# A change to a kernel

A Trainium2 kernel in raw Bass. Each change is traced through the code before it is run; then its result is given, and at the end why.

## The inputs

From the reference program:

~~~python
D_MODEL = 1024
BATCH = 1
SEQ = 512
DEPTH = 2
CHUNK = 64
N_META = 16
ROPE_THETA = 500000.0
ROPE_FRACTION = 4
NORM_EPS = 1e-6
HGRN_HEADS = 4
HGRN_HEAD_DIM = 128
HGRN_WIDTH = HGRN_HEADS * HGRN_HEAD_DIM
ATT_HEADS = 8
ATT_KV_HEADS = 2
ATT_HEAD_DIM = 64
ATT_GROUP = ATT_HEADS // ATT_KV_HEADS
ATT_WIDTH = ATT_HEADS * ATT_HEAD_DIM
ATT_KV_WIDTH = ATT_KV_HEADS * ATT_HEAD_DIM
IDX_HEADS = 8
IDX_HEAD_DIM = 32
TOPK_MAX = 256
Q_BLOCK = 128
N_BRANCHES = 2
N_GROUPS = 4
EXPERTS_PER_GROUP = 8
N_EXPERTS = N_GROUPS * EXPERTS_PER_GROUP
EXPERT_TOP_K = 2
EXPERT_FF = D_MODEL // 4
IN_SPLITS = (HGRN_WIDTH, HGRN_WIDTH, HGRN_WIDTH, HGRN_WIDTH,
             ATT_WIDTH, ATT_KV_WIDTH, ATT_KV_WIDTH,
             IDX_HEADS * IDX_HEAD_DIM, IDX_HEAD_DIM, IDX_HEADS,
             D_MODEL, D_MODEL)
IN_WIDTH = sum(IN_SPLITS)
kernel_name = "hybrid_hgrn2_dsa_hiermoe_streaming"
_drawn_inputs = setup_inputs
def setup_inputs(seed: int = 0) -> dict:
    key = jax.random.key(seed)
    ks = jax.random.split(key, 20)
    f32 = jnp.float32
    nrm = lambda k, shape, s: jax.random.normal(k, shape, f32) * s
    D = D_MODEL
    return {
        "x": nrm(ks[0], (BATCH, SEQ, D), 1.0),
        "meta_tokens": nrm(ks[1], (N_META, D), 1.0),
        "mix_norm_g": 1.0 + nrm(ks[2], (DEPTH, D), 0.02),
        "w_in": nrm(ks[3], (DEPTH, D, IN_WIDTH), D ** -0.5),
        "hgrn_lb_logits": nrm(ks[4], (DEPTH, HGRN_WIDTH), 0.5),
        "hgrn_norm_g": 1.0 + nrm(ks[5], (DEPTH, HGRN_WIDTH), 0.02),
        "idx_k_norm_g": 1.0 + nrm(ks[6], (DEPTH, IDX_HEAD_DIM), 0.02),
        "w_branch_hgrn": nrm(ks[7], (DEPTH, HGRN_WIDTH, D), HGRN_WIDTH ** -0.5),
        "w_branch_dsa": nrm(ks[8], (DEPTH, ATT_WIDTH, D), ATT_WIDTH ** -0.5),
        "w_out": nrm(ks[9], (DEPTH, D, D), D ** -0.5),
        "ffn_norm_g": 1.0 + nrm(ks[10], (DEPTH, D), 0.02),
        "router_group_w": nrm(ks[11], (DEPTH, D, N_GROUPS), D ** -0.5),
        "router_group_b": nrm(ks[12], (DEPTH, N_GROUPS), 0.01),
        "router_expert_w": nrm(ks[13], (DEPTH, D, N_EXPERTS), D ** -0.5),
        "router_expert_b": nrm(ks[14], (DEPTH, N_EXPERTS), 0.01),
        "w_expert_gate": nrm(ks[15], (DEPTH, N_EXPERTS, D, EXPERT_FF), D ** -0.5),
        "w_expert_up": nrm(ks[16], (DEPTH, N_EXPERTS, D, EXPERT_FF), D ** -0.5),
        "w_expert_down": nrm(ks[17], (DEPTH, N_EXPERTS, EXPERT_FF, D), EXPERT_FF ** -0.5),
        "final_norm_g": 1.0 + nrm(ks[18], (D,), 0.02),
    }
def setup_inputs(seed=0):
    import zlib
    import numpy as np
    out = dict(_drawn_inputs(seed))
    spreads = {}
    factors = {}
    for name, (base, spread) in spreads.items():
        noise = np.random.default_rng([zlib.crc32(name.encode()), seed]).standard_normal(out[name].shape)
        drawn = base * np.exp(spread * noise) if base else spread * noise
        out[name] = __import__('jax').numpy.asarray(drawn.astype(out[name].dtype))
    for name, factor in factors.items():
        out[name] = (out[name] * factor).astype(out[name].dtype)
    return out
~~~

## The kernel

This version passes the check below. Parts that the changes do not touch are left out, as marked.

~~~python
from contextlib import ExitStack
import concourse.bass as bass
from concourse import mybir
import numpy as np
F32 = mybir.dt.float32
F32R = mybir.dt.float32r
I32 = mybir.dt.int32
U8 = mybir.dt.uint8
ALU = mybir.AluOpType
ACT = mybir.ActivationFunctionType
AX = mybir.AxisListType.X
P = 128
D = 1024
KC = D // P
SEQ, NMETA = 512, 16
LT = SEQ + NMETA
DEPTH = 2
EPS = 1e-6
NT = 5
T0 = [0, 16, 144, 272, 400]
TS = [16, 128, 128, 128, 128]
# ... lines 22 to 26 left out
NG, EPG = 4, 8
NE = NG * EPG
FF = D // 4
SLOTS = 64
XBLK = (2 * LT) // SLOTS
NBLK = NE + XBLK
# ... lines 33 to 43 stand in the diff
              **{("hg", q): ("gb", 4 + q) for q in range(4)}, **{("gb0", q): ("hg", q) for q in range(4)},
              **{("wo0", q): ("gb", q) for q in range(4)},
# ... lines 46 to 56 left out
def index_order():
# ... lines 58 to 66 left out
    for h in range(IH):
        yield ("ix", NT - 1, h)
def level_order():
# ... lines 70 to 75 stand in the diff
        jobs.extend(names)
        return len(jobs) - 1
# ... lines 78 to 86 left out
        last[c] = add(*[(c, j) for j in range(HH)])
# ... lines 88 to 110 left out
    add(*FILL[len(groups):])
# ... lines 112 to 137 stand in the diff
for _s in range(2):
# ... lines 139 to 166 left out
        half = 2 ** (l - 1)
        lv[:, l] = (sb_ // (2 * half) == tb_ // (2 * half)) & (sb_ % (2 * half) < half) & (tb_ % (2 * half) >= half)
    cols = [
        np.eye(P), np.ones((P, P)), (s < t),
        rope(AD), rope(ID),
        np.broadcast_to(np.arange(64.0), (P, 64)), np.broadcast_to(np.arange(NBLK, dtype=float), (P, NBLK)),
        np.broadcast_to(np.arange(NE, dtype=float), (P, NE)),
        np.broadcast_to(np.arange(NG, 0, -1.0), (P, NG)), np.broadcast_to(np.arange(EPG, 0, -1.0), (P, EPG)),
# ... lines 175 to 180 left out
def program(nc, a, out):
    _, sizes, _ = shape_constants()
    with ExitStack() as ctx:
        start = {}
        def sb(name, shape, dt=F32):
            start[name] = -(-nc.sbuf_base // 32) * 32
            return ctx.enter_context(nc.sbuf_tensor(name, shape, dt))
        def rounded(name, over, first, n):
            return nc.alloc_sbuf_tensor_at(name, [P, n], F32R, offset=start[over] + 4 * first)[:, :]
        sem = {n: ctx.enter_context(nc.semaphore(n)) for n in PER}
        for n in ("const_load", "x_load", "init", "lbe", "out_done", "fin_ss", "fin_g", "fin_rms", "fin_y", "settled", "y_init"):
            sem[n] = ctx.enter_context(nc.semaphore(n))
        h = sb("resid", [P, NT, D])
        xnT = sb("xnT", [P, KC, LT])
        gu_ring = sb("gu_ring", [P, 2, 4096])
        dn_ring = sb("dn_ring", [P, 2, 2048])
        r1 = sb("r1", [P, 3 * 2560])
        pr = sb("pr", [P, 4224])
# ... lines 199 to 202 left out
        S0 = sb("S", [P, HH, HD])
        diag = S0[:, :, :].rearrange("p h (j t) -> p h j t", t=BLK)
        ptb = sb("ptb", [P, 2, 1024])
# ... lines 206 to 209 left out
        hq, hk, hb = (r1[:, n * 2560:n * 2560 + HH * LT].rearrange("p (h t) -> p h t", h=HH) for n in range(3))
        mrg = r1[:, 2560:2560 + 8 * LT].rearrange("p (c t) -> p c t", c=8)
# ... lines 212 to 218 stand in the diff
        xgT = r1[:, 4096:4608].rearrange("p (c s) -> p c s", c=KC)
        am = r1[:, 7168:7296].rearrange("p (j s) -> p j s", j=2)
        xn = pr[:, 0:2048].rearrange("p (u n) -> p u n", u=2)
# ... lines 222 to 232 left out
        ybT = r2[:, 4752:4752 + 4 * LT].rearrange("p (c t) -> p c t", c=4)
# ... lines 234 to 240 stand in the diff
            expert0[:, 4096:6144], dn_ring[:, 1, :], dn_ring[:, 0, :], r2[:, 4096:6144])]
        gB = ptb[:, 0, :]
        rel = ptb[:, :, 0:LT]
        S = [S0, ptb[:, 1, 0:HH * HD].rearrange("p (h e) -> p h e", h=HH)]
# ... lines 245 to 249 left out
        ident, ones, tri, rope_a, rope_i, io64, ioblk, ioe, descg, desce, kthr, tokid, reset = (
# ... lines 251 to 257 left out
        ss, rms, rstd = tiny(NT), tiny(NT), tiny(NT)
# ... lines 259 to 266 left out
        eps_t = tiny(1)
# ... lines 268 to 270 left out
        wcomb = tiny(2 * NT).rearrange("p (a i) -> p a i", a=2)
        rto = [2048]
        def rtt(n):
            rto[0] += n
            return pr[:, rto[0] - n:rto[0]]
# ... lines 276 to 283 left out
        eq = rtt(NT * EPG).rearrange("p (i e) -> p i e", i=NT)
        oh = rtt(2 * NT * EPG).rearrange("p (a i e) -> p a i e", a=2, i=NT)
# ... lines 286 to 292 stand in the diff
        nxk = rtt(NE * KMAX).rearrange("p (n k) -> p n k", n=NE)
        nx, inc, off = rtt(NE), rtt(NE), rtt(NE)
        qk_ = rtt(2 * NT * KMAX).rearrange("p (a k) -> p a k", k=KMAX)
        qq, pos, blk, isov, slotf = (rtt(2 * NT) for _ in range(5))
        Bm = ptb[:, 0, 0:2 * NT * NBLK].rearrange("p (a n) -> p a n", n=NBLK)
        Am = ptb[:, 1, 0:2 * NT * SLOTS].rearrange("p (a n) -> p a n", n=SLOTS)
# ... lines 299 to 304 stand in the diff
        xei = sb("xei", [1, XBLK], I32)
# ... lines 306 to 308 left out
        sga = [r2[:, 4224:4224 + LT], r1[:, 6784:6784 + LT]]
# ... lines 310 to 315 stand in the diff
        yl = rounded("y_dsa_low", "r2", 4752, 4 * LT).rearrange("p (c t) -> p c t", c=4)
        ml = rounded("merged_low", "r1", 2560, KC * LT).rearrange("p (c t) -> p c t", c=KC)
# ... lines 318 to 320 left out
        def parts(name):
            slot, nk, nn = CHUNKS.index(name) % 2, 4 if name == "wb" else KC, {"k3": 40, "wb": 1024}.get(name, 512)
            high = {"k3": high_b[:, 4096:], "k1": high_b, "wb": high_b, "wo1": high_b}.get(name, high_a)
            return [x[:, 0:nk * nn].rearrange("p (c n) -> p c n", c=nk) for x in (gu_ring[:, slot, :], high, gu_low[slot])]
        def quarter(name, q):
            n = {"k3": 40, "wb": 2 * P}.get(name, P)
            return slice(q * n, (q + 1) * n)
# ... lines 328 to 332 left out
        def job_slab(job):
            return slab(JOBS[job])
# ... lines 335 to 339 left out
        xrow = nc.dram_tensor("xrow", (LT, D), F32, kind="Internal").ap()
        hrow = nc.dram_tensor("hrow", (LT, D), F32, kind="Internal").ap()
        gates = nc.dram_tensor("gates", (P, 2 * 8, LT), F32, kind="Internal").ap()
        yrow = nc.dram_tensor("yrow", (NBLK * SLOTS, D), F32, kind="Internal").ap()
        def bc(ap, axis, n):
            ap = ap.unsqueeze(axis)
            shape = list(ap.shape)
            shape[axis] = n
            return ap.broadcast_to(shape)
        xslices = [(0, 0, NMETA, "meta", 0)] + [(i, 0, TS[i], "x", T0[i] - NMETA) for i in range(1, NT)]
        block = ctx.enter_context(nc.Block())
        def settle(eng):
            eng.sem_inc(sem["settled"], 1)
        @block.sync
        def _(sp):
# ... lines 355 to 359 left out
                sp.dma_start(h[r:r + n, i, :], s).then_inc(sem["x_load"], 16)
            w_in = a["w_in"].rearrange("(l p c) n -> l p c n", l=DEPTH, p=P)
            with sp.Fori(0, DEPTH) as L:
                def at(name, k):
                    return sem[name], L * PER[name] + (START.get(name, 0) + k)
# ... lines 365 to 391 left out
                def load_gate_up(e, b):
                    for m, name in enumerate(("w_expert_gate", "w_expert_up")):
                        sp.dma_start(wgu[b][:, m, :, :],
                                     a[name][bass.ds((L * NE + e) * D, D), :].rearrange("(p c) f -> p c f", p=P)).then_inc(
                                         sem[f"wg{b}"], 16)
                def load_down(e, b):
                    sp.dma_start(wdn[b],
# ... lines 399 to 404 stand in the diff
                            settle(sp)
# ... lines 406 to 422 left out
                            sem["rw_load"], 16)
                        sp.wait_ge(*at("h_out", 16 * NT))
                        for i in range(NT):
                            sp.dma_start(h[0:TS[i], i, :], hrow[T0[i]:T0[i] + TS[i], :]).then_inc(sem["h_in"], 16)
# ... lines 427 to 459 left out
        def _(pe):
            mm, tr = nc.tensor.matmul, nc.tensor.transpose
            pe.wait_ge(sem["const_load"], 48)
            pe.wait_ge(sem["init"], INITS)
            with pe.Fori(0, DEPTH) as L:
                def at(name, k):
                    return sem[name], L * PER[name] + (START.get(name, 0) + k)
                def take(job):
                    n = JOBS[job]
                    pe.wait_ge(*at(f"free{n % 4}", n // 4))
                    return job_slab(job)
                def freed(job):
                    pe.wait_ge(*at(f"free{JOBS[job] % 4}", JOBS[job] // 4 + 1))
                def chunk(name):
# ... lines 474 to 491 stand in the diff
                    for i in tiles:
                        s = take((*job, i))
                        settle(pe)
                        for c in range(KC):
                            for k, (x, w) in enumerate(((xh, wh), (xh, wl), (x_low, wh))):
                                last = mm(s[0:TS[i], 0:n], x[:, c, T0[i]:T0[i] + TS[i]], w[:, c, :],
                                          start=c == 0 and k == 0, stop=c == KC - 1 and k == 2)
                        last.then_inc(sem["pe_done"], 1)
# ... lines 500 to 505 left out
                    last.then_inc(sem["pe_done"], 1)
                def project(name, key, j0, n, q0=0):
                    _, wh, wl = parts(name)
                    for j in range(q0, q0 + n):
# ... lines 510 to 513 left out
                        for lo, hi in ((0, LT // 2), (LT // 2, LT)):
                            for c in range(KC):
                                for k, (w, x) in enumerate(((wh, xh), (wh, xl), (wl, xh))):
# ... lines 517 to 523 stand in the diff
                s = take(("k3t", 0))
# ... lines 525 to 529 left out
                last.then_inc(sem["pe_done"], 1)
# ... lines 531 to 539 left out
                    tr(s[:, 256:256 + n], ikdup[0:n, i, :, :].rearrange("p r d -> p (r d)"), idn).then_inc(sem["pe_done"], 1)
# ... lines 541 to 550 left out
                    last.then_inc(sem["pe_done"], 1)
# ... lines 552 to 558 left out
                    last.then_inc(sem["pe_done"], 1)
# ... lines 560 to 582 left out
                    last.then_inc(sem["pe_done"], 1)
# ... lines 584 to 614 left out
                    last.then_inc(sem["pe_done"], 1)
# ... lines 616 to 621 left out
                    last.then_inc(sem["pe_done"], 1)
# ... lines 623 to 635 left out
                    last.then_inc(sem["pe_done"], 1)
# ... lines 637 to 652 left out
                    last.then_inc(sem["pe_done"], 1)
# ... lines 654 to 671 left out
                        last.then_inc(sem["pe_done"], 1)
# ... lines 673 to 687 left out
                        last.then_inc(sem["pe_done"], 1)
# ... lines 689 to 698 left out
                    last.then_inc(sem["pe_done"], 1)
# ... lines 700 to 704 left out
                for c in range(8):
# ... lines 706 to 709 left out
                    for lo, hi in ((0, LT // 2), (LT // 2, LT)):
                        for j in range(4):
                            for k, (w, y) in enumerate(((wh, yh), (wh, yl), (wl, yh))):
# ... lines 713 to 721 stand in the diff
                    freed(("xt2", i))
                    for c in range(KC):
# ... lines 724 to 743 stand in the diff
                def transposes(e, u):
# ... lines 745 to 766 left out
                    last.then_inc(sem["ft_done"], 1)
# ... lines 768 to 776 left out
                    last.then_inc(sem["d_done"], 1)
# ... lines 778 to 827 left out
        def _(dve):
            V = nc.vector
            tt, ts, stt = V.tensor_tensor, V.tensor_scalar, V.scalar_tensor_tensor
            V.memset(r1[:, 0:2560], 0.0).then_inc(sem["init"], 1)
            V.memset(small[:, :], 1.0).then_inc(sem["init"], 1)
            V.memset(sc[:, :, :], 0.0).then_inc(sem["init"], 1)
            for name in START:
                dve.sem_inc(sem[name], START[name])
            dve.wait_ge(sem["const_load"], 48)
            V.tensor_copy(lvm[:, :, :].rearrange("p l t -> p (l t)"), dn_ring[:, 0, 0:INNER * BLK]).then_inc(sem["init"], 1)
            dve.wait_ge(sem["init"], INITS)
            V.memset(lb, 0.0).then_inc(sem["init"], 1)
            tt(lb1, lbl[:, 0, :], lbl[:, 1, :], ALU.subtract).then_inc(sem["init"], 1)
            dve.wait_ge(sem["lbe"], 1)
            V.tensor_scalar_add(lb1, lb1, 1.0).then_inc(sem["init"], 1)
            dve.wait_ge(sem["init"], INITS + 3)
            V.reciprocal(lb1, lb1).then_inc(sem["init"], 1)
            dve.wait_ge(sem["init"], INITS + 4)
            with dve.Fori(0, DEPTH) as L:
                n_ = [0]
                def at(name, k):
                    return sem[name], L * PER[name] + (START.get(name, 0) + k)
# ... lines 850 to 855 left out
                def link(ins):
                    after(chained(ins))
                def done(job):
                    dve.wait_ge(*at("pe_done", JOBS[job] + 1))
                def free(job):
# ... lines 861 to 881 stand in the diff
                settle(dve)
                for i in range(NT):
                    dve.wait_ge(*at("xh_ready", i + 1))
                    cols = slice(T0[i], T0[i] + TS[i])
                    tt(xl[:, :, cols], job_slab(("xt", i)).rearrange("p (c t) -> p c t", c=KC)[:, :, 0:TS[i]],
                       xh[:, :, cols].bitcast(F32), ALU.subtract).then_inc(*free(("xt", i)))
# ... lines 888 to 898 left out
                V.tensor_reduce(kss, ikq, AX, ALU.add).then_inc(sem["ksq_ready"], 1)
# ... lines 900 to 972 left out
                def take_level(p, l):
# ... lines 974 to 985 left out
                    else:
                        half = 2 ** (l - 1)
                        for r in range(0, P, 2 * half):
                            last = V.tensor_copy(AT[r:r + half, hs, 1:, r + half:r + 2 * half],
                                                 s[r:r + half, 0:2 * (NT - 1) * half].rearrange("p (h j t) -> p h j t", h=2, t=half))
# ... lines 991 to 996 stand in the diff
                    for i in range(1, NT):
# ... lines 998 to 1058 left out
                last.then_inc(sem["at_full"], 1)
# ... lines 1060 to 1118 left out
                    tt(ml[:, c, :], mrg[:, c, :], xh[:, c, :].bitcast(F32), ALU.subtract).then_inc(sem["ml_ready"], 1)
                freed(("wa", 7))
                for c in range(8):
# ... lines 1122 to 1125 left out
                    tt(x, wide(("wb", c)), x, ALU.mult).then_inc(*free(("wb", c)))
                    freed(("wb", c))
# ... lines 1128 to 1148 stand in the diff
                link(V.tensor_reduce(gmax, lgg, AX, ALU.max))
                tt(ge, lgg, bc(gmax, 2, NG), ALU.subtract).then_inc(sem["rt_ready"], 1)
# ... lines 1151 to 1162 left out
                tt(dd, m12[:, 1], m12[:, 0], ALU.subtract).then_inc(sem["rt_ready"], 1)
                first_of(ls2, m12[:, 1], oh[:, 1], desce, EPG, eq)
                for c in range(2):
# ... lines 1166 to 1172 stand in the diff
                link(V.reciprocal(wcomb[:, 0], gs))
# ... lines 1174 to 1200 left out
                link(tt(blk, o_, qq, ALU.add))
# ... lines 1202 to 1212 stand in the diff
                link(V.tensor_reduce(xef, xcm, AX, ALU.add))
# ... lines 1214 to 1216 left out
                V.tensor_copy(idx[:, :], job_slab(("slot",))[0:SLOTS, 0:NBLK]).then_inc(*free(("slot",)))
# ... lines 1218 to 1226 left out
                        sem["am_done"], 1)
# ... lines 1228 to 1243 left out
                    dve.sem_inc(sem["ov_am"], XBLK)
# ... lines 1245 to 1254 stand in the diff
            dve.wait_ge(sem["fin_g"], 16)
            V.reciprocal(rstd, rms).then_inc(sem["fin_rms"], 1)
            dve.wait_ge(sem["fin_rms"], 2)
            for i in range(NT):
                n = TS[i]
                stt(h[0:n, i, :], h[0:n, i, :], rstd[0:n, i:i + 1], gB[0:n, :], ALU.mult, ALU.mult).then_inc(sem["fin_y"], 1)
# ... lines 1261 to 1266 stand in the diff
            with act.Fori(0, DEPTH) as L:
                n_ = [0]
                def at(name, k):
                    return sem[name], L * PER[name] + (START.get(name, 0) + k)
                def link(ins):
                    n_[0] += 1
                    ins.then_inc(sem["act"], 1)
                    act.wait_ge(*at("act", n_[0]))
                def done(job):
                    act.wait_ge(*at("pe_done", JOBS[job] + 1))
                def free(job):
# ... lines 1278 to 1294 stand in the diff
                    if (name, q) in HIGH_AFTER:
                        done(HIGH_AFTER[name, q])
                    settle(act)
                    w, high, _ = parts(name)
                    cols = quarter(name, q)
                    A(high[:, :, cols], w[:, :, cols], ACT.Copy).then_inc(sem["part_high"], 1)
                act.wait_ge(*at("d_done", 0))
                act.dma_start(ik_g, a["idx_k_norm_g"][bass.ds(L, 1), :].broadcast_to([P, ID])).then_inc(sem["par_load"], 16)
                act.dma_start(rb, a["router_b"][bass.ds(L, 1), :].broadcast_to([P, 36])).then_inc(sem["par_load"], 16)
# ... lines 1304 to 1310 stand in the diff
                      ACT.Copy).then_inc(sem["xh_ready"], 1)
# ... lines 1312 to 1314 left out
                for name, c0, n in (("k3", 1024, 40), ("k2", 512, 512), ("k1", 0, 512)):
                    if name == "k3":
                        done(("k3", 0))
                        A(k3f[0:40, :], wide(("k3", 0))[0:40, :], ACT.Copy).then_inc(*free(("k3", 0)))
# ... lines 1319 to 1479 left out
                            A(yh[:, c, :], ybT[:, c, :], ACT.Copy).then_inc(sem["yh_ready"], 1)
# ... lines 1481 to 1488 left out
                for c in range(2, 4):
                    A(yh[:, c, :], ybT[:, c, :], ACT.Copy).then_inc(sem["yh_ready"], 1)
                for q in range(4):
                    high_part("wo0", q)
                for c in range(8):
                    act.wait_ge(*at("mg_ready", c + 1))
# ... lines 1495 to 1507 stand in the diff
                A(ed, dd, ACT.Exp).then_inc(sem["rt_exp"], 1)
                def gate_up_out(e, u):
                    act.wait_ge(*at("g_done", e + 1))
                    act.wait_ge(*at("ft_done", e - 1))
                    A(guo[:, u, :], slab(1)[:, u * 512:u * 512 + FF], ACT.Copy).then_inc(sem["ge_done"], 1)
                def silu(e, u):
                    act.wait_ge(*at("ft_done", e + 1))
                    act.wait_ge(*at("am_done", e - 1))
                    A(sg[:, u, :].rearrange("p (j s) -> p j s", j=2), halves(u)[:, :, 0:SLOTS], ACT.Silu).then_inc(sem["si_done"], 1)
# ... lines 1517 to 1520 left out
                    A(ysb[:, u, :], slab(2)[:, u * 512:(u + 1) * 512], ACT.Copy).then_inc(sem["y_done"], 1)
# ... lines 1522 to 1560 left out
            act.wait_ge(sem["d_done"], DEPTH * PER["d_done"] + START["d_done"])
# ... lines 1562 to 1564 left out
                act.wait_ge(sem["cb_done"], (DEPTH - 1) * PER["cb_done"] + START["cb_done"] + 2 * (i + 1))
# ... lines 1566 to 1573 left out
        def _(pool):
            G = nc.gpsimd
            for r in (pr[:, :], ptb[:, :, :], AT[:, :, :, :], vA[:, :, :], S0[:, :, :]):
                G.memset(r, 0.0).then_inc(sem["init"], 1)
            pool.wait_ge(sem["init"], INITS - 1)
            G.memset(eps_t, EPS).then_inc(sem["init"], 1)
            pool.wait_ge(sem["x_load"], 16 * len(xslices))
            with pool.Fori(0, DEPTH) as L:
                def at(name, k):
                    return sem[name], L * PER[name] + (START.get(name, 0) + k)
                def low_part(name, q):
                    pool.wait_ge(*at("part_high", UNITS[name, q] + 1))
# ... lines 1586 to 1601 stand in the diff
                        G.memset(S0[:, :, :], 0.0).then_inc(sem["at_clear"], 1)
                pool.wait_ge(*at("at_clear", 1))
# ... lines 1604 to 1614 left out
                for hd in range(HH):
                    pool.wait_ge(*at(*freed_at(("ot", NT - 1))))
                    q_ = hq[:, hd, :]
# ... lines 1618 to 1630 stand in the diff
                settle(pool)
                for e in range(NE):
                    pool.wait_ge(*at("t_done", e - 1))
                    settle(pool)
                    pool.indirect_dma_start(xg[0:SLOTS, e % 2, :], None, xrow, bass.IndirectOffsetOnAxis(ap=idx[:, e:e + 1], axis=0)).then_inc(
# ... lines 1636 to 1664 left out
                pool.wait_ge(sem["ov_yd"], L * (16 * XBLK) + 16 * XBLK)
# ... lines 1666 to 1679 stand in the diff
    import concourse.bacc as bacc
    from concourse.bass_utils import run_bass_kernel_spmd
    consts, _, lvm = shape_constants()
    arrays = dict(
# ... lines 1684 to 1688 left out
        ffn_norm_g=ffn_norm_g, router_w=np.concatenate([router_group_w, router_expert_w], -1).reshape(DEPTH * D, NG + NE),
# ... lines 1690 to 1699 left out
~~~

## The check

Each version is built for the chip and then run in the instruction-level simulator with its race detector on. The run must end, and the outputs must be finite and agree with the reference within bounds. A version can fail by a data race, a semaphore race, a deadlock, NaN or inf, wrong values, a read of memory that it has not written, or a refusal by the build. The simulator fills memory that was never written with NaN and refuses most reads of bytes that still belong to an earlier tile.

## Change 1, to the kernel above

~~~diff
--- before.py
+++ after.py
@@ -33,11 +33,16 @@
 KMAX = LT // SLOTS
 REPL, HIDDEN, SENT, NEG = -3e38, -2e38, 3e38, -1e30
 SCALAR_MIN = -3e38
-INITS = 10
+INITS = 12
 C_HQ, C_HF, C_HI, C_HG, C_AQ, C_AK, C_IK, C_GA, C_GB = 0, 512, 1024, 1536, 2048, 2560, 3072, 3112, 4136
 CHUNKS = ["k3", "k2", "k1", "hi", "hf", "hq", "ga0", "ga1", "gb1", "hg", "gb0", "wa", "wb", "wo0", "wo1"]
 SPLIT = ["k3", "k2", "k1", "hi", "hf", "hq", "ga0", "ga1", "gb1", "hg", "gb0", "wb", "wo0", "wo1"]
 UNITS = {u: n for n, u in enumerate((c, q) for c in SPLIT for q in range(1 if c == "k3" else 4))}
+VSPLIT = ("k3", "k2", "hf", "wo0", "wo1")
+LOW = {}
+for _c, _q in UNITS:
+    _e = "v" if _c in VSPLIT else "p"
+    LOW[_c, _q] = ("low_" + _e, 1 + len([u for u in LOW.values() if u[0] == "low_" + _e]))
 HIGH_AFTER = {**{("hi", q): ("k2", NT - 1) for q in range(4)}, **{("hf", q): ("hi", NT - 1) for q in range(4)},
               **{("hq", q): ("hf", q) for q in range(4)}, **{("ga0", q): ("hq", q) for q in range(4)},
               **{("ga1", q): ("ga", q) for q in range(4)}, **{("gb1", q): ("ga", 4 + q) for q in range(4)},
@@ -70,6 +75,21 @@
     for m in range(HP * LEVELS):
         yield ("lv", m // LEVELS, m % LEVELS)
 FILL = GATES[SLOT3:] + [("wa", c) for c in range(8)]
+def output_order():
+    done = []
+    for half, i in [(0, 0), (0, 1), (0, 2), (0, 3), (1, 0), (1, 1), (1, 2), (1, 3), (0, 4), (1, 4)]:
+        yield ("wo", half, i)
+        if half == 0 and i < 4:
+            continue
+        done.append((half, i))
+        k = len(done) - 2
+        if k >= 1:
+            yield ("ro", k - 1)
+        if k >= 0:
+            yield ("xt2", k)
+    yield ("ro", NT - 2)
+    yield ("xt2", NT - 1)
+    yield ("ro", NT - 1)
 def plan_jobs():
     jobs, last = [], {}
     def add(*names):
@@ -112,26 +132,22 @@
     for c, key in (("ga0", ("ga", 3)), ("ga1", ("ga", 7)), ("gb0", ("gb", 3)), ("gb1", ("gb", 7)), ("hi", ("hi", NT - 1)), ("hg", ("hg", 3)), ("wa", ("wa", 7))):
         last[c] = jobs.index(key)
     last["wb"] = add(*[("wb", c) for c in range(8)])
-    last["wo0"] = add(*[("wo", 0, i) for i in range(NT)])
-    last["wo1"] = add(*[("wo", 1, i) for i in range(NT)])
-    add(("xt2", 0), ("xt2", 1))
-    for i in range(2, NT):
-        add(("ro", i - 2), ("xt2", i))
-    last["ro"] = add(("ro", NT - 2), ("ro", NT - 1))
+    last["ro"] = add(*output_order())
+    last["wo0"], last["wo1"] = (jobs.index(("wo", half, NT - 1)) for half in range(2))
     add(("rank",), ("slot",))
     return {j: n for n, j in enumerate(jobs)}, last
 JOBS, LAST = plan_jobs()
 NJ = len(JOBS)
 PER_SLAB = [len([n for n in JOBS.values() if n % 4 == s]) for s in range(4)]
-DVE_OPS, ACT_OPS = 270, 14
+DVE_OPS, ACT_OPS = 279, 14
 PER = dict(
-    pe_done=NJ, dve=DVE_OPS, act=ACT_OPS, ss_ready=0, rms_ready=2, xn_ready=2 * NT, ksq_ready=1,
+    pe_done=NJ, dve=DVE_OPS, act=ACT_OPS, ss_ready=0, rms_ready=2 * NT, xn_ready=2 * NT, ksq_ready=1,
     kn_ready=1, rope_i=1, rope_a=1, gs0=48, gs1=48, gs2=32, gs3=64, ga_in0=64, ga_in1=64, gb_in=16, rs_ready=1, e_ready=HH, lnf_ready=HH, k_ready=HH, hk_ready=HH, f_done=HH, rel_used=32, d_ready=STEPS + HP, ex_ready=STEPS + 2 * HP, qe_ready=STEPS,
     qb_ready=HP, kw_ready=HP, sq_ready=HH, ya_ready=1, mx_ready=40, p_ready=40, pn_ready=40, pt_used=20, mg_ready=8,
     xw0=48, xw1=32, rt_ready=2, rt_exp=2, c_ready=1, ab_ready=1, idx_ready=1, base_ready=1, sidx_ready=1,
     g_load=32, par_load=48, lb_ready=1, lb_ln=1, xg0=16 * NE // 2, xg1=16 * NE // 2, t_done=NE, x_ready=NE, g_done=NE,
-    ge_done=NE, ft_done=NE, si_done=NE, am_done=NE, d_done=NE, y_done=NE, yd0=32 * NE // 2, yd1=32 * NE // 2, rw_load=16, at_clear=1, at_full=1, yg0=48, yg1=48, yg2=32, yg3=32, cb_done=2 * NT, r1_clear=1,
-    part_high=len(UNITS), part_low=len(UNITS), xh_ready=NT, mh_ready=8, ml_ready=8, yh_ready=4, yl_ready=4, h_out=16 * NT, h_in=16 * NT,
+    ge_done=NE, ft_done=NE, si_done=NE, am_done=NE, d_done=NE, y_done=NE, yd0=32 * NE // 2, yd1=32 * NE // 2, rw_load=16, at_clear=1, at_full=1, **{f"yg{k}": 16 for k in range(2 * NT)}, cb_done=2 * NT, r1_clear=1,
+    part_high=len(UNITS), **{e: len([u for u in LOW.values() if u[0] == e]) for e in ("low_v", "low_p")}, xh_ready=NT, mh_ready=8, ml_ready=8, yh_ready=4, yl_ready=4, h_out=16 * NT, h_in=16 * NT,
 )
 for _s in range(4):
     PER[f"free{_s}"] = PER_SLAB[_s]
@@ -212,7 +228,6 @@
         xg = r1[:, 0:2048].rearrange("p (u n) -> p u n", u=2)
         ysb = r1[:, 2048:3072].rearrange("p (u n) -> p u n", u=2)
         yov = r1[:, 2048:3072]
-        yg = r1[:, 0:4096].rearrange("p (u n) -> p u n", u=4)
         xT = r1[:, 4096:5120].rearrange("p (u c s) -> p u c s", u=2, c=KC)
         guo = r1[:, 6144:6656].rearrange("p (u n) -> p u n", u=2)
         act_ = r1[:, 7168:7424].rearrange("p (u j s) -> p u j s", u=2, j=2)
@@ -234,7 +249,9 @@
         ovw = r2[:, 0:6144]
         sg = r2[:, 6144:6400].rearrange("p (u n) -> p u n", u=2)
         gu_low = [rounded(f"gate_up_low{u}", "gu_ring", 4096 * u, 4096) for u in range(2)]
+        yg = [r1[:, k * D:(k + 1) * D] for k in range(4)]
         expert0 = nc.alloc_sbuf_tensor_at("expert0", [P, 6144], F32, offset=start["AT"])[:, :]
+        yg += [expert0[:, k * D:(k + 1) * D] for k in range(6)]
         wgu = [x.rearrange("p (m c f) -> p m c f", m=2, c=KC) for x in (
             expert0[:, 0:4096], gu_ring[:, 1, :], gu_ring[:, 0, :], r2[:, 0:4096])]
         wdn = [x.rearrange("p (j n) -> p j n", j=2) for x in (
@@ -286,7 +303,9 @@
         dd = rtt(NT)
         ed = rtt(NT)
         CC = rtt(2 * NT * NE).rearrange("p (a i n) -> p a i n", a=2, i=NT)
+        rtt(-rto[0] % 8)
         Cs = rtt(NT * NE).rearrange("p (i n) -> p i n", i=NT)
+        rt_cs = rto[0]
         tmpC = rtt(2 * NT * NE).rearrange("p (a i n) -> p a i n", a=2, i=NT)
         rk = rtt(6 * NE).rearrange("p (i n) -> p i n", i=6)
         rsel, esel, osel = (rtt(2 * NT).rearrange("p (a i) -> p a i", a=2) for _ in range(3))
@@ -299,6 +318,7 @@
         xef = rtt(XBLK)
         xcm = r1[:, 5632:5632 + XBLK * NE].rearrange("p (x n) -> p x n", n=NE)
         lbl = sb("lbl", [P, 2, HH])
+        counters = sb("counters", [P, 2, P], F32R)
         sidx = sb("sidx", [P, 2 * NT], I32)
         idx = sb("idx", [SLOTS, NBLK], I32)
         stage = sb("stage", [SLOTS, 1], I32)
@@ -310,6 +330,9 @@
         gate_ring = r2[:, 3168:3168 + 3 * LT].rearrange("p (u t) -> p u t", u=3)
         def gate_row(n):
             return gate_ring[:, n % 3, :] if n < 8 else sgb[:, n - 4, :] if n < SLOT3 else osq[:, n - SLOT3, :]
+        Csr = rounded("chosen_r", "pr", rt_cs - NT * NE, NT * NE).rearrange("p (i n) -> p i n", i=NT)
+        Bmr = rounded("block_r", "ptb", 0, 2 * NT * NBLK).rearrange("p (a n) -> p a n", n=NBLK)
+        Amr = rounded("slot_r", "ptb", 1024, 2 * NT * SLOTS).rearrange("p (a n) -> p a n", n=SLOTS)
         xh = rounded("x_high", "xnT", 0, KC * LT).rearrange("p (c t) -> p c t", c=KC)
         xl = rounded("x_low", "resid", 0, KC * LT).rearrange("p (c t) -> p c t", c=KC)
         yh = rounded("y_dsa_high", "sc", 0, 4 * LT).rearrange("p (c t) -> p c t", c=4)
@@ -399,6 +422,11 @@
                                  a["w_expert_down"][bass.ds((L * NE + e) * FF, FF), :].rearrange("(j p) n -> p j n", p=P)).then_inc(
                                      sem[f"wd{b}"], 16)
                 for n, name in enumerate(CHUNKS):
+                    if name == "k1":
+                        for i in range(NT):
+                            sp.wait_ge(*at("cb_done", 2 * (i + 1) - 2 * NT))
+                            settle(sp)
+                            sp.dma_start(hrow[T0[i]:T0[i] + TS[i], :], h[0:TS[i], i, :]).then_inc(sem["h_out"], 16)
                     if name == "wb":
                         for s_ in range(3):
                             sp.wait_ge(*at(f"gs{s_}", PER[f"gs{s_}"]))
@@ -474,18 +502,15 @@
                     n = CHUNKS.index(name)
                     pe.wait_ge(*at(f"gu{n % 2}", 16 * (n // 2 + 1)))
                     return gu_ring[:, n % 2, :]
-                def norm_transposes(job, k0, then=None):
-                    for i in range(NT):
-                        if then and i >= 2:
-                            then(i - 2)
-                        s = take((job, i))
-                        pe.wait_ge(*at("xn_ready", k0 + i + 1))
-                        settle(pe)
-                        for c in range(KC):
-                            last = tr(s[:, c * P:c * P + TS[i]], xn[0:TS[i], i % 2, c:D:KC], ident[0:TS[i], 0:TS[i]])
-                        last.then_inc(sem["pe_done"], 1)
+                def norm_transposes(job, k0, i):
+                    s = take((job, i))
+                    pe.wait_ge(*at("xn_ready", k0 + i + 1))
+                    settle(pe)
+                    for c in range(KC):
+                        last = tr(s[:, c * P:c * P + TS[i]], xn[0:TS[i], i % 2, c:D:KC], ident[0:TS[i], 0:TS[i]])
+                    last.then_inc(sem["pe_done"], 1)
                 def low_parts(name, q):
-                    pe.wait_ge(*at("part_low", UNITS[name, q] + 1))
+                    pe.wait_ge(*at(*LOW[name, q]))
                 def token_major(name, n, x_low, job, tiles=range(NT)):
                     low_parts(name, 3)
                     _, wh, wl = parts(name)
@@ -517,7 +542,8 @@
                                     last = mm(o[:, lo:hi], w[:, c, quarter(name, j)], x[:, c, lo:hi],
                                               start=c == 0 and k == 0, stop=c == KC - 1 and k == 2)
                         last.then_inc(sem["pe_done"], 1)
-                norm_transposes("xt", 0)
+                for i in range(NT):
+                    norm_transposes("xt", 0, i)
                 freed(("xt", NT - 1))
                 project("k3", "k3", 0, 1)
                 token_major("k2", 512, xl, ("k2",))
@@ -713,9 +739,6 @@
                                 last = mm(o[:, lo:hi], w[:, j, c * P:(c + 1) * P], y[:, j, lo:hi],
                                           start=j == 0 and k == 0, stop=j == 3 and k == 2)
                     last.then_inc(sem["pe_done"], 1)
-                for half in range(2):
-                    pe.wait_ge(*at("ml_ready", 8))
-                    token_major(f"wo{half}", 512, ml, ("wo", half))
                 def router(i):
                     s = take(("ro", i))
                     settle(pe)
@@ -724,20 +747,25 @@
                         last = mm(s[0:TS[i], 0:36], xnT[:, c, T0[i]:T0[i] + TS[i]], rw[:, c, :], start=c == 0, stop=c == KC - 1)
                     last.then_inc(sem["pe_done"], 1)
                 pe.wait_ge(*at("rw_load", 16))
-                norm_transposes("xt2", NT, router)
-                router(NT - 2)
-                router(NT - 1)
+                pe.wait_ge(*at("ml_ready", 8))
+                for job in output_order():
+                    if job[0] == "wo":
+                        token_major(f"wo{job[1]}", 512, ml, ("wo", job[1]), (job[2],))
+                    elif job[0] == "xt2":
+                        norm_transposes("xt2", NT, job[1])
+                    else:
+                        router(job[1])
                 s = take(("rank",))
                 pe.wait_ge(*at("c_ready", 1))
-                for m, lhs in enumerate((tri, ones)):
+                for m in range(2):
                     for k in range(NT):
-                        last = mm(s[:, (m * NT + k) * NE:(m * NT + k + 1) * NE], lhs[0:TS[k], :], Cs[0:TS[k], k, :],
+                        last = mm(s[:, (m * NT + k) * NE:(m * NT + k + 1) * NE], counters[0:TS[k], m, :], Csr[0:TS[k], k, :],
                                   start=True, stop=True)
                 last.then_inc(sem["pe_done"], 1)
                 s = take(("slot",))
                 pe.wait_ge(*at("ab_ready", 1))
                 for n in range(2 * NT):
-                    last = mm(s[0:SLOTS, 0:NBLK], Am[0:TS[n % NT], n, :], Bm[0:TS[n % NT], n, :], start=n == 0, stop=n == 2 * NT - 1)
+                    last = mm(s[0:SLOTS, 0:NBLK], Amr[0:TS[n % NT], n, :], Bmr[0:TS[n % NT], n, :], start=n == 0, stop=n == 2 * NT - 1)
                 last.then_inc(sem["pe_done"], 1)
                 for s_ in range(4):
                     pe.wait_ge(*at(f"free{s_}", PER_SLAB[s_]))
@@ -861,21 +889,27 @@
                     return sem[f"free{JOBS[job] % 4}"], 1
                 def freed(job):
                     dve.wait_ge(*at(f"free{JOBS[job] % 4}", JOBS[job] // 4 + 1))
-                def norm_rows(k0, then=None):
-                    dve.wait_ge(*at("rms_ready", 1 + (k0 > 0)))
+                def low_part(name, q):
+                    dve.wait_ge(*at("part_high", UNITS[name, q] + 1))
+                    w, high, low = parts(name)
+                    cols = quarter(name, q)
+                    tt(low[:, :, cols], w[:, :, cols], high[:, :, cols].bitcast(F32), ALU.subtract).then_inc(sem["low_v"], 1)
+                def norm_row(k0, i):
+                    dve.wait_ge(*at("rms_ready", k0 + i + 1))
                     dve.wait_ge(*at("g_load", 16 * (1 + (k0 > 0))))
-                    link(V.reciprocal(rstd, rms))
-                    for i in range(NT):
-                        n = TS[i]
-                        if i >= 2:
-                            done(("xt2" if k0 else "xt", i - 2))
-                            if k0:
-                                dve.wait_ge(*at(f"xw{i % 2}", 16 * (i // 2)))
-                        stt(xn[0:n, i % 2, :], h[0:n, i, :], rstd[0:n, i:i + 1], gB[0:n, :], ALU.mult, ALU.mult).then_inc(
-                            sem["xn_ready"], 1)
-                        if then and i >= 2:
-                            then(i - 2)
-                norm_rows(0)
+                    link(V.reciprocal(rstd[:, i:i + 1], rms[:, i:i + 1]))
+                    n = TS[i]
+                    if i >= 2:
+                        done(("xt2" if k0 else "xt", i - 2))
+                        if k0:
+                            dve.wait_ge(*at(f"xw{i % 2}", 16 * (i // 2)))
+                    stt(xn[0:n, i % 2, :], h[0:n, i, :], rstd[0:n, i:i + 1], gB[0:n, :], ALU.mult, ALU.mult).then_inc(
+                        sem["xn_ready"], 1)
+                low_part("k3", 0)
+                for i in range(NT):
+                    norm_row(0, i)
+                    if i < 4:
+                        low_part("k2", i)
                 V.memset(sc[:, 0, 4:4 + W[0]], 0.0)
                 dve.wait_ge(*at("xn_ready", NT))
                 dve.wait_ge(*at("h_out", 16 * NT))
@@ -991,6 +1025,8 @@
                     last.then_inc(*free(("lv", p, l)))
                 for i in range(1, NT):
                     for hd in range(IH):
+                        if i == NT - 1 and hd % 2 == 0:
+                            low_part("hf", hd // 2)
                         index_score(i, hd)
                 cur, rounds = {}, (TOPK + 4) // 8
                 def select(r):
@@ -1128,21 +1164,27 @@
                     tt(mrg[:, c, :], mrg[:, c, :], x, ALU.add).then_inc(sem["mg_ready"], 1)
                     if c > 0:
                         merged_low(c - 1)
+                    if c % 2:
+                        low_part("wo0", c // 2)
                 merged_low(7)
                 dve.wait_ge(*at("h_in", 16 * NT))
                 settle(dve)
-                for half in range(2):
-                    for i in range(NT):
-                        n = TS[i]
-                        done(("wo", half, i))
-                        o = h[0:n, i, half * 512:(half + 1) * 512]
-                        tt(o, job_slab(("wo", half, i))[0:n, 0:512], o, ALU.add).then_inc(*free(("wo", half, i)))
                 def logits(i):
                     done(("ro", i))
                     tt(lg[0:TS[i], i, :], job_slab(("ro", i))[0:TS[i], 0:36], rb[0:TS[i], :], ALU.add).then_inc(*free(("ro", i)))
-                norm_rows(NT, logits)
-                logits(NT - 2)
-                logits(NT - 1)
+                for job in output_order():
+                    i = job[-1]
+                    if job[0] == "wo":
+                        n, half = TS[i], job[1]
+                        done(job)
+                        o = h[0:n, i, half * 512:(half + 1) * 512]
+                        tt(o, job_slab(job)[0:n, 0:512], o, ALU.add).then_inc(*free(job))
+                        if half == 0 and i < 4:
+                            low_part("wo1", i)
+                    elif job[0] == "xt2":
+                        norm_row(NT, i)
+                    else:
+                        logits(i)
                 for i in range(NT):
                     freed(("ro", i))
                 lgg, lge = lg[:, :, 0:NG], lg[:, :, NG:].rearrange("p i (g e) -> p i g e", g=NG)
@@ -1166,7 +1208,7 @@
                     for g in range(NG):
                         last = tt(CC[:, c].rearrange("p i (g e) -> p i g e", g=NG)[:, :, g, :], bc(goh[:, :, g], 2, EPG), oh[:, c], ALU.mult)
                 link(last)
-                tt(Cs, CC[:, 0], CC[:, 1], ALU.add).then_inc(sem["c_ready"], 1)
+                tt(Csr, CC[:, 0], CC[:, 1], ALU.add).then_inc(sem["c_ready"], 1)
                 dve.wait_ge(*at("rt_exp", 2))
                 link(V.tensor_reduce(gs, ge, AX, ALU.add))
                 link(stt(gs, ed, 1.0, gs, ALU.add, ALU.mult))
@@ -1202,11 +1244,12 @@
                 link(stt(blk, blk, float(NE - 1), e_, ALU.add, ALU.subtract))
                 link(tt(blk, blk, isov, ALU.mult))
                 link(tt(blk, blk, e_, ALU.add))
-                tt(Am, bc(io64, 1, 2 * NT), bc(pos, 2, SLOTS), ALU.is_equal)
+                tt(Amr, bc(io64, 1, 2 * NT), bc(pos, 2, SLOTS), ALU.is_equal)
                 link(tt(Bm, bc(ioblk, 1, 2 * NT), bc(blk, 2, NBLK), ALU.is_equal))
                 bm4 = Bm.rearrange("p (c i) n -> p c i n", c=2)
-                tt(bm4[:, 0], bm4[:, 0], bc(tokid, 2, NBLK), ALU.mult)
-                tt(bm4[:, 1], bm4[:, 1], bc(tokid, 2, NBLK), ALU.mult).then_inc(sem["ab_ready"], 1)
+                bmr4 = Bmr.rearrange("p (c i) n -> p c i n", c=2)
+                tt(bmr4[:, 0], bm4[:, 0], bc(tokid, 2, NBLK), ALU.mult)
+                tt(bmr4[:, 1], bm4[:, 1], bc(tokid, 2, NBLK), ALU.mult).then_inc(sem["ab_ready"], 1)
                 link(stt(slotf, blk, float(SLOTS), pos, ALU.mult, ALU.add))
                 V.tensor_copy(sidx[:, :], slotf).then_inc(sem["sidx_ready"], 1)
                 link(tt(xcm, bc(inc, 1, XBLK), bc(ioblk[:, 0:XBLK], 2, NE), ALU.is_le))
@@ -1245,10 +1288,10 @@
                 for k in range(2 * NT):
                     i, c = k // 2, k % 2
                     n = TS[i]
-                    dve.wait_ge(*at(f"yg{k % 4}", 16 * (k // 4 + 1)))
+                    dve.wait_ge(*at(f"yg{k}", 16))
                     if c:
                         dve.wait_ge(*at("cb_done", k))
-                    stt(h[0:n, i, :], yg[0:n, k % 4, :], wcomb[0:n, c, i:i + 1], h[0:n, i, :], ALU.mult, ALU.add).then_inc(
+                    stt(h[0:n, i, :], yg[k][0:n, :], wcomb[0:n, c, i:i + 1], h[0:n, i, :], ALU.mult, ALU.add).then_inc(
                         sem["cb_done"], 1)
                 assert n_[0] == PER["dve"], n_[0]
             dve.wait_ge(sem["fin_rms"], 1)
@@ -1261,6 +1304,9 @@
         @block.scalar
         def _(act):
             A = nc.scalar.activation
+            act.wait_ge(sem["const_load"], 48)
+            for m, x in enumerate((tri, ones)):
+                A(counters[:, m, :], x, ACT.Copy).then_inc(sem["init"], 1)
             act.wait_ge(sem["init"], INITS + 2)
             A(lb1, lb1, ACT.Exp).then_inc(sem["lbe"], 1)
             act.wait_ge(sem["x_load"], 16 * len(xslices))
@@ -1278,17 +1324,12 @@
                     return sem[f"free{JOBS[job] % 4}"], 1
                 def freed(job):
                     act.wait_ge(*at(f"free{JOBS[job] % 4}", JOBS[job] // 4 + 1))
-                def row_rms(weight):
+                def load_scale(weight):
                     act.dma_start(gB, a[weight][bass.ds(L, 1), :].broadcast_to([P, D])).then_inc(sem["g_load"], 16)
-                    for i in range(NT):
-                        if weight == "ffn_norm_g":
-                            freed(("wo", 0, i))
-                            freed(("wo", 1, i))
-                        else:
-                            act.wait_ge(*at("cb_done", 2 * (i + 1) - 2 * NT))
-                        n = TS[i]
-                        link(A(pr[0:n, 2048:3072], h[0:n, i, :], ACT.Square, accum_out=ss[0:n, i:i + 1]))
-                    A(rms, ss, ACT.Sqrt, scale=1.0 / D, bias=eps_t).then_inc(sem["rms_ready"], 1)
+                def row_rms(i):
+                    n = TS[i]
+                    link(A(pr[0:n, 2048:3072], h[0:n, i, :], ACT.Square, accum_out=ss[0:n, i:i + 1]))
+                    A(rms[:, i:i + 1], ss[:, i:i + 1], ACT.Sqrt, scale=1.0 / D, bias=eps_t).then_inc(sem["rms_ready"], 1)
                 def high_part(name, q):
                     n = CHUNKS.index(name)
                     act.wait_ge(*at(f"gu{n % 2}", 16 * (n // 2 + 1)))
@@ -1304,7 +1345,10 @@
                 act.dma_start(hn_g, a["hgrn_norm_g"][bass.ds(L * P, P), :]).then_inc(sem["par_load"], 16)
                 for name, q in (("k3", 0), ("k2", 0), ("k2", 1), ("k2", 2), ("k2", 3)):
                     high_part(name, q)
-                row_rms("mix_norm_g")
+                load_scale("mix_norm_g")
+                for i in range(NT):
+                    act.wait_ge(*at("cb_done", 2 * (i + 1) - 2 * NT))
+                    row_rms(i)
                 for i in range(NT):
                     done(("xt", i))
                     A(xh[:, :, T0[i]:T0[i] + TS[i]], job_slab(("xt", i)).rearrange("p (c t) -> p c t", c=KC)[:, :, 0:TS[i]],
@@ -1495,13 +1539,19 @@
                     A(xh[:, c, :], mrg[:, c, :], ACT.Copy).then_inc(sem["mh_ready"], 1)
                 for q in range(4):
                     high_part("wo1", q)
-                row_rms("ffn_norm_g")
-                for i in range(NT):
-                    act.wait_ge(*at("xn_ready", NT + i + 1))
-                    act.dma_start(xrow[T0[i]:T0[i] + TS[i], :], xn[0:TS[i], i % 2, :]).then_inc(sem[f"xw{i % 2}"], 16)
-                    done(("xt2", i))
-                    A(xnT[:, :, T0[i]:T0[i] + TS[i]], job_slab(("xt2", i)).rearrange("p (c t) -> p c t", c=KC)[:, :, 0:TS[i]],
-                      ACT.Copy).then_inc(*free(("xt2", i)))
+                load_scale("ffn_norm_g")
+                for job in output_order():
+                    i = job[-1]
+                    if job[0] == "wo" and (job[1] == 1):
+                        freed(("wo", 0, i))
+                        freed(("wo", 1, i))
+                        row_rms(i)
+                    elif job[0] == "xt2":
+                        act.wait_ge(*at("xn_ready", NT + i + 1))
+                        act.dma_start(xrow[T0[i]:T0[i] + TS[i], :], xn[0:TS[i], i % 2, :]).then_inc(sem[f"xw{i % 2}"], 16)
+                        done(("xt2", i))
+                        A(xnT[:, :, T0[i]:T0[i] + TS[i]], job_slab(("xt2", i)).rearrange("p (c t) -> p c t", c=KC)[:, :, 0:TS[i]],
+                          ACT.Copy).then_inc(*free(("xt2", i)))
                 act.wait_ge(*at("rt_ready", 1))
                 A(ge, ge, ACT.Exp).then_inc(sem["rt_exp"], 1)
                 act.wait_ge(*at("rt_ready", 2))
@@ -1586,16 +1636,13 @@
                     w, high, low = parts(name)
                     cols = quarter(name, q)
                     G.tensor_tensor(low[:, :, cols], w[:, :, cols], high[:, :, cols].bitcast(F32), ALU.subtract).then_inc(
-                        sem["part_low"], 1)
-                for i in range(NT):
-                    pool.wait_ge(*at("cb_done", 2 * (i + 1) - 2 * NT))
-                    settle(pool)
-                    pool.dma_start(hrow[T0[i]:T0[i] + TS[i], :], h[0:TS[i], i, :]).then_inc(sem["h_out"], 16)
+                        sem["low_p"], 1)
                 for name in SPLIT[:SPLIT.index("gb1")]:
-                    for q in range(1 if name == "k3" else 4):
-                        low_part(name, q)
+                    for q in range(4):
+                        if name not in VSPLIT:
+                            low_part(name, q)
                     if name == "k2":
-                        pool.wait_ge(*at("d_done", 0))
+                        pool.wait_ge(*at("cb_done", 0))
                         settle(pool)
                         G.memset(r1[:, 0:NT * 1064], 0.0).then_inc(sem["r1_clear"], 1)
                         G.memset(AT[:, :, :, :], 0.0)
@@ -1618,13 +1665,12 @@
                     G.tensor_tensor(osq[:, hd, :], q_, q_, ALU.mult).then_inc(sem["sq_ready"], 1)
                 for q in range(2, 4):
                     low_part("gb0", q)
-                for name in SPLIT[SPLIT.index("wb"):]:
-                    for q in range(4):
-                        if name == "wb" and q in (1, 2):
-                            for c in ((0, 1) if q == 1 else (2, 3)):
-                                pool.wait_ge(*at("yh_ready", c + 1))
-                                G.tensor_tensor(yl[:, c, :], ybT[:, c, :], yh[:, c, :].bitcast(F32), ALU.subtract).then_inc(sem["yl_ready"], 1)
-                        low_part(name, q)
+                for q in range(4):
+                    if q in (1, 2):
+                        for c in ((0, 1) if q == 1 else (2, 3)):
+                            pool.wait_ge(*at("yh_ready", c + 1))
+                            G.tensor_tensor(yl[:, c, :], ybT[:, c, :], yh[:, c, :].bitcast(F32), ALU.subtract).then_inc(sem["yl_ready"], 1)
+                    low_part("wb", q)
                 pool.wait_ge(*at("xw0", 48))
                 pool.wait_ge(*at("xw1", 32))
                 pool.wait_ge(*at(*freed_at(("slot",))))
@@ -1666,14 +1712,11 @@
                 pool.wait_ge(*at("sidx_ready", 1))
                 settle(pool)
                 for k in range(2 * NT):
-                    if k >= 4:
-                        pool.wait_ge(*at("cb_done", k - 3))
-                        settle(pool)
                     i, c = k // 2, k % 2
                     n = TS[i]
-                    pool.indirect_dma_start(yg[0:n, k % 4, :], None, yrow,
+                    pool.indirect_dma_start(yg[k][0:n, :], None, yrow,
                                             bass.IndirectOffsetOnAxis(ap=sidx[0:n, c * NT + i:c * NT + i + 1], axis=0)).then_inc(
-                                                sem[f"yg{k % 4}"], 16)
+                                                sem[f"yg{k}"], 16)
 def kernel(x, meta_tokens, mix_norm_g, w_in, hgrn_lb_logits, hgrn_norm_g, idx_k_norm_g, w_branch_hgrn,
            w_branch_dsa, w_out, ffn_norm_g, router_group_w, router_group_b, router_expert_w, router_expert_b,
            w_expert_gate, w_expert_up, w_expert_down, final_norm_g):
~~~

### Trace

1. The diff, in order.
- Constants: INITS 10→12; `VSPLIT` and `LOW` split `part_low` into `low_v`/`low_p`.
- `output_order()` is a new generator that drives `plan_jobs`, PE, DVE and ACT.
- DVE_OPS 270→279; `rms_ready` 2→10; `yg0..yg9` of 16 each.
- `yg` becomes four buffers in r1 and six in `expert0`.
- pr gets alignment padding; `counters` is a new F32R tensor, and `Csr`, `Bmr`, `Amr` are new F32R views.
- SP takes the hrow stores from pool, ahead of chunk k1.
- PE: per-tile `norm_transposes`, interleaved tail, F32R rank and slot matmuls.
- DVE: `low_part`, `norm_row`, interleaved tail, rounded writes, ten yg waits.
- ACT: counters copies, `load_scale`, per-tile `row_rms`, interleaved tail.
- Pool: fewer low parts, `cb_done` wait, gathers without back-pressure.

2. `INITS`. DVE gives 3 memsets and the lvm copy (4), pool 5 memsets, ACT now 2: 11, so `pool.wait_ge(sem["init"], INITS - 1)` waits for exactly 11, and the eps memset makes 12. DVE then adds its next two, for ACT's 14. ACT increments after `const_load` and before its own wait on 14. No circle here.

3. `LOW`. For VSPLIT: k3 gives 1, k2 gives 2..5, hf 6..9, wo0 10..13, wo1 14..17. DVE issues k3, k2 interleaved, hf in the i=4 index loop, wo0 at odd c, wo1 in the tail: the same order. Pool's names keep SPLIT order. The counts agree with `PER`.

4. `output_order()` by hand, with `done` starting empty. The entries (0,0)..(0,3) yield wo and hit `continue`.
- (1,0): length 1, k=-1, nothing.
- (1,1): length 2, k=0, yields xt2 0.
- (1,2): k=1, yields ro 0, xt2 1.
- (1,3): k=2, yields ro 1, xt2 2.
- (0,4): the test `half == 0 and i < 4` is false, so it is appended: k=3, yields ro 2, xt2 3.
- (1,4): k=4, yields ro 3, xt2 4.
- After the loop: `yield ("ro", NT - 2)` is ro 3, `yield ("xt2", NT - 1)` is xt2 4, then ro 4.

So ro 3 and xt2 4 come out twice. Also, xt2 3 follows only (0,4), which needs just tile 3's norm; that placement is harmless.

5. Does anything remove the duplicates? `jobs.extend(names)` keeps them, and `{j: n for n, j in enumerate(jobs)}` keeps the last index. Let w be the index of ("wo",1,4). The list continues w+1 ro 3, w+2 xt2 4, w+3 ro 3, w+4 xt2 4, w+5 ro 4. Hence `JOBS[("ro",3)]` = w+3 and `JOBS[("xt2",4)]` = w+4. `NJ = len(JOBS)` is two short of the list.

6. Does the build refuse that? `assert n_[0] == PER["dve"]`: two `norm_rows` links went away; `norm_row` links 5 times for the first norm, and 6 times in the tail because xt2 4 repeats. 270 - 2 + 11 = 279, which matches `DVE_OPS`. The other `link` calls in the diff are unchanged. The assert holds and confirms six tail calls.

7. Follow the three engines in layer 0 at the tail. Each earlier job posts `pe_done` once, so after wo(1,4) PE has posted w+1.
- PE, first ro 3: `take(("ro",3))` uses slab (w+3)%4 and waits its free count for (w+3)//4. That slab's previous job is w-1, which in list order is ("ro",2) (w-3 wo(0,4), w-2... recounted in the next step).

8. Correction of positions: the list runs wo(0,4), ro 2, xt2 3, wo(1,4), so wo(0,4)=w-3, ro 2=w-2, xt2 3=w-1. The slab's previous job is therefore xt2 3, which ACT frees after its copy. ACT reaches it: `row_rms(3)` came at wo(1,3), and DVE's `norm_row(NT, 3)` precedes wo(1,4). So PE passes; ro 3 posts `pe_done` = w+2.

9. PE's next job is xt2 4: `pe.wait_ge(*at("xn_ready", k0 + i + 1))` asks for 5+4+1 = 10. Posted so far: 5 from the first norm and 4 for tiles 0..3, which is 9. The tenth must come from DVE's `norm_row(NT, 4)`.

10. DVE's order after wo(1,4) is `logits(3)` first, then `norm_row(NT, 4)`. `logits(3)` begins with `done(("ro", i))`, that is `pe_done` ≥ JOBS+1 = w+4. `pe_done` is w+2, and PE cannot post another until xn_ready is 10. DVE cannot reach `norm_row(NT, 4)` until PE posts two more. ACT's xt2 4 branch itself waits on `xn_ready` 10. Can anything else raise either semaphore? `pe_done` comes only from PE jobs, `xn_ready` only from `norm_row`. The circle is closed on every schedule.

11. The moved hrow stores. Pool used to wait `x_load` before its loop. SP issues `sp.dma_start(h[r:r + n, i, :], s)` and, in layer 0, reaches the store past `cb_done`, which START presumably credits. No printed SP line waits `x_load` between them; lines 365 to 391 and the waits of chunks k3 and k2 are left out. The Trainium skill's DMA page says two DMAs of one queue are not ordered for a read of earlier written bytes. A possible race; how the detector treats one queue is not shown.

12. Shared pr scratch. ACT's `row_rms` squares into pr[2048:3072], while `rtt` hands out pr from 2048 upwards. In the interleaved tail, `logits(0)` may precede `row_rms(3)` or `row_rms(4)`. Whether `lg` comes from `rtt` or `tiny` is on a left-out line, so this stays undecided.

13. The combine buffers. `yg[9]` ends at float 6144 of `expert0`, its declared width. Pool now clears r1 and AT only after `cb_done` of the previous layer, which covers DVE's reads of all ten. Each `yg{k}` gains 16 per layer and is waited at 16. This holds.

14. Rounded operands. `counters` is written as F32R by ACT, and PE waits INITS, which counts those two writes. `Csr`, `Amr`, `Bmr` are written by DVE before `c_ready` and `ab_ready`. `Bmr` is produced in place from `Bm` after a `link`. `rt_cs - NT*NE` is a multiple of 8 after the padding. Nothing wrong appears here.

15. Weighing. Step 10 is certain on every schedule: PE waits for the tenth xn_ready, DVE for `pe_done` w+4. Step 11 comes earlier in time but rests on unseen lines and detector treatment, and step 12 rests on an unseen allocation. The forecast is a deadlock in the tail of layer 0.

Verdict before the run: it deadlocks (chance of passing: 4 in 100).

### Result

The version failed with a data race.

~~~text
RaceCondition: Single-core race (core 0)
READ(resid) without proper synchronization with prior op WRITE(resid) that updates x_load to 16, but this READ only waited on x_load >= 0. Both are SDMA packets (numbered per (queue, engine) ring, over the whole run, in the order their producers registered them): prior is packets on HWDGE queue of SP (qSPDynamicHW) engines 0,1,2,3,4,5,6,7,8,9,10,11,12,13,14,15 (#3 on engine 0); current is packets on HWDGE queue of SP (qSPDynamicHW) engines 0,1,2,3,4,5,6,7,8,9,10,11,12,13,14,15 (#10 on engine 0): same ring (engine 0), but no packet from #3 up to (not including) #10 carries DMB, and a bit on the [cut]
Prior Instruction I-68 :  SP DMACopy out=[dt.float32@resid_set:[[5120, 16], [1, 1024]]] in=[dt.float32@meta_tokens_set:[[1024, 16], [1, 1024]]] queue=qSPDynamicHW mode=Copy oob_is_err=True cce_op=AluOpType.bypass single_packet=False ant_dge_precooked=True  update:S[x_load]+=16
Current Instruction I-106 :  SP DMACopy out=[dt.float32@hrow_set:[[1024, 16], [1, 1024]]] in=[dt.float32@resid_set:[[5120, 16], [1, 1024]]] queue=qSPDynamicHW mode=Copy oob_is_err=True cce_op=AluOpType.bypass single_packet=False ant_dge_precooked=True  update:S[h_out]+=16
~~~

## Trying a fix

The message is the race of step 11: SP's load I-68 of `resid` raises `x_load` to 16, and SP's `hrow` store I-106 reads it having waited for `x_load >= 0`. SP needs the full `x_load` count. Step 10's deadlock follows, so both repeated jobs and one DVE link go. Step 12's overlap is likely, so the tail squares move.

~~~diff
--- before.py
+++ after.py
@@ -88,6 +88,4 @@
         if k >= 0:
             yield ("xt2", k)
-    yield ("ro", NT - 2)
-    yield ("xt2", NT - 1)
     yield ("ro", NT - 1)
 def plan_jobs():
@@ -140,5 +138,5 @@
 NJ = len(JOBS)
 PER_SLAB = [len([n for n in JOBS.values() if n % 4 == s]) for s in range(4)]
-DVE_OPS, ACT_OPS = 279, 14
+DVE_OPS, ACT_OPS = 278, 14
 PER = dict(
     pe_done=NJ, dve=DVE_OPS, act=ACT_OPS, ss_ready=0, rms_ready=2 * NT, xn_ready=2 * NT, ksq_ready=1,
@@ -424,4 +422,5 @@
                 for n, name in enumerate(CHUNKS):
                     if name == "k1":
+                        sp.wait_ge(sem["x_load"], 16 * len(xslices))
                         for i in range(NT):
                             sp.wait_ge(*at("cb_done", 2 * (i + 1) - 2 * NT))
@@ -1327,7 +1326,7 @@
                 def load_scale(weight):
                     act.dma_start(gB, a[weight][bass.ds(L, 1), :].broadcast_to([P, D])).then_inc(sem["g_load"], 16)
-                def row_rms(i):
+                def row_rms(i, scratch):
                     n = TS[i]
-                    link(A(pr[0:n, 2048:3072], h[0:n, i, :], ACT.Square, accum_out=ss[0:n, i:i + 1]))
+                    link(A(scratch[0:n, :], h[0:n, i, :], ACT.Square, accum_out=ss[0:n, i:i + 1]))
                     A(rms[:, i:i + 1], ss[:, i:i + 1], ACT.Sqrt, scale=1.0 / D, bias=eps_t).then_inc(sem["rms_ready"], 1)
                 def high_part(name, q):
@@ -1349,5 +1348,5 @@
                 for i in range(NT):
                     act.wait_ge(*at("cb_done", 2 * (i + 1) - 2 * NT))
-                    row_rms(i)
+                    row_rms(i, pr[:, 2048:3072])
                 for i in range(NT):
                     done(("xt", i))
@@ -1546,5 +1545,5 @@
                         freed(("wo", 0, i))
                         freed(("wo", 1, i))
-                        row_rms(i)
+                        row_rms(i, ptb[:, 1, :])
                     elif job[0] == "xt2":
                         act.wait_ge(*at("xn_ready", NT + i + 1))
~~~

The full `x_load` count lands before SP's first store. The tail becomes ro 3, xt2 4, ro 4 with each job once, so PE, DVE and ACT agree, and DVE links are 268 + 10 = 278. The squares avoid `pr` and use `ptb[:, 1, :]`, whose earlier readers should be finished through `mg_ready`. Left-out users of `ptb`, or the wider combine buffers over `expert0`, could still race; a pass is somewhat more likely than not. Chance of passing: 60 in 100.

The patched version passed the check.

The run confirms the patch as a whole, though not on a chip. It cures the race: the store now follows the loads, and SP's `k1` load waits for them too. By the code, removing the two yields takes away the hang and makes the link count 278; no run showed the hang. The move of the tail squares to `ptb[:, 1, :]` was a guess at the left-out allocation of `lg`; the run of the patched version proves neither its need nor step 12's overlap.

## Why change 1 failed

Pool's `pool.wait_ge(sem["x_load"], 16 * len(xslices))` before its layer loop protected these stores before the change. Of the waits printed on SP, `cb_done` stood before them, and in layer 0 it does not hold them back; for the left-out lines the message settles it, with `x_load >= 0`.

The Trainium skill's DMA page gives the rule: on one engine and queue a later DMA may read before an earlier one's write has landed. The full completion count orders them, here 80 for five slices. By that page a chip could be harmed too: stale bytes in `hrow` come back into `h` through the `h_in` load.

The trace in hindsight. Step 11 found the right place, "The moved hrow stores", but called it only a possible race. It left open how the detector treats one queue, although the page it cited says that sharing a queue is no substitute for the semaphore.

Step 15 then ranked the deadlock of step 10 first. That deadlock sits in the tail of layer 0, long after these stores, and a missing wait is just as certain on every schedule.

Steps 4 to 6 and 8 to 10 hold, but the hang was never run: the race stopped the failing version first, and the patched version no longer has the two extra yields. Step 7's slip over the slab's previous job was corrected in step 8. Step 12 stays undecided here, because the patched version moved the squares.

To carry over. When a DMA moves to another issuing engine, list the waits its old engine had passed, those before the loop included, and for each that the DMA depends on find the same wait, or another that implies it, on the new one; sharing a queue with the DMA that wrote its source does not order the read.
